# A change to a kernel

A Trainium2 kernel in Tile. Each change is traced through the code before it is run; then its result is given, and at the end why.

## The inputs

From the reference program:

~~~python
D_MODEL = 1024
BATCH = 1
SEQ = 1024
DEPTH = 2
GRID_W = 64
CTX_LEN = 256
HEAD_DIM = 64
N_Q_HEADS = 8
N_KV_HEADS = 2
Q_GROUP = N_Q_HEADS // N_KV_HEADS
ATTN_WIDTH = N_Q_HEADS * HEAD_DIM
KV_WIDTH = N_KV_HEADS * HEAD_DIM
CHUNK = 128
N_SG_GROUPS = 4
SG_WIDTH = D_MODEL - ATTN_WIDTH
SG_GROUP_DIM = SG_WIDTH // N_SG_GROUPS
IN_WIDTH = ATTN_WIDTH + 2 * KV_WIDTH + 2 * SG_WIDTH
Q_BLOCK = 128
ROPE_THETA = 10000.0
AXIS_ROPE_DIM = HEAD_DIM // 2
CONV_WIDTH = 31
D_FF = ((8 * D_MODEL // 3 + 255) // 256) * 256
N_EVEN = (DEPTH + 1) // 2
N_ODD = DEPTH // 2
EPS = 1e-6
kernel_name = "hybrid_attn_sgmlp_conformer_dit"
_first_inputs = setup_inputs
_narrow_inputs = setup_inputs
~~~

The reference program's inputs, by name, type and shape:

~~~text
x: float32 [1, 1024, 1024]
c: float32 [1, 1024]
ctx: float32 [1, 256, 1024]
c_ctx: float32 [1024]
w_mod: float32 [2, 1024, 6144]
b_mod: float32 [2, 6144]
g_mix: float32 [2, 1024]
g_ffn: float32 [2, 1024]
w_ffn_in: float32 [2, 1024, 5632]
w_ffn_out: float32 [2, 2816, 1024]
w_in: float32 [1, 1024, 1792]
q_gain: float32 [1, 64]
k_gain: float32 [1, 64]
w_sp: float32 [1, 4, 128, 128]
b_sp: float32 [1, 4, 128]
w_out: float32 [1, 1024, 1024]
w_pw1: float32 [1, 1024, 2048]
b_pw1: float32 [1, 2048]
w_dw: float32 [1, 31, 1024]
b_dw: float32 [1, 1024]
ln_g: float32 [1, 1024]
ln_b: float32 [1, 1024]
w_pw2: float32 [1, 1024, 1024]
b_pw2: float32 [1, 1024]
g_final: float32 [1024]
~~~

## The kernel

This version passes the check below.

~~~python
from collections import deque
from contextlib import ExitStack
from itertools import chain
import numpy as np
import concourse.bass as bass
import concourse.tile as tile
from concourse import mybir
from concourse.masks import make_identity
from concourse._compat import with_exitstack
F32 = mybir.dt.float32
F32R = mybir.dt.float32r
AF = mybir.ActivationFunctionType
ALU = mybir.AluOpType
AX = mybir.AxisListType
P = 128
D = 1024
KD = D // P
SEQ = 1024
HALF = 512
NA = 496
NB = SEQ - NA
CTX = 256
NQ = 8
HD = 64
D_FF = 2816
NFF = D_FF // P
NCH = NFF // 2
NKT = (CTX + SEQ) // P
TAPS = 31
PAD = TAPS // 2
EPS = 1e-6
C_C2 = 0
C_BMOD = 16
C_GMIX = C_BMOD + 96
C_GFFN = C_GMIX + 16
C_BPW1 = C_GFFN + 16
C_BPW2 = C_BPW1 + 16
C_BDW = C_BPW2 + 8
C_LNG = C_BDW + 8
C_LNB = C_LNG + 8
C_GFIN = C_LNB + 8
C_WDW = C_GFIN + 8
NCOL = C_WDW + 8 * TAPS
@with_exitstack
def hybrid_kernel(
    ctx: ExitStack,
    tc: tile.TileContext,
    xT: bass.AP,
    ctxT: bass.AP,
    pcol: bass.AP,
    gains: bass.AP,
    bsp: bass.AP,
    rope: bass.AP,
    wspT: bass.AP,
    wm_a: bass.AP,
    wm_b: bass.AP,
    w_in: bass.AP,
    w_out: bass.AP,
    ffn_in: bass.AP,
    ffn_out: bass.AP,
    pw1: bass.AP,
    pw2: bass.AP,
    outT: bass.AP,
):
    nc = tc.nc
    PS = bass.MemoryType.PSUM
    const = ctx.enter_context(tc.tile_pool(name="const", bufs=1))
    small = ctx.enter_context(tc.tile_pool(name="small", bufs=2))
    hpool = ctx.enter_context(tc.tile_pool(name="hpool", bufs=16))
    npool = ctx.enter_context(tc.tile_pool(name="npool", bufs=3))
    xpool = ctx.enter_context(tc.tile_pool(name="xpool", bufs=2))
    blkp = ctx.enter_context(tc.tile_pool(name="blkp", bufs=17))
    wpool = ctx.enter_context(tc.tile_pool(name="wpool", bufs=4))
    rawp = ctx.enter_context(tc.tile_pool(name="rawp", bufs=3))
    pa = ctx.enter_context(tc.tile_pool(name="pa", bufs=6, space=PS))
    pcn = ctx.enter_context(tc.tile_pool(name="pcn", bufs=2, space=PS))
    def htile(name="h", n=HALF):
        return hpool.tile([P, NB], F32, name=name, tag="h")[:, 0:n]
    def ntile(n=HALF, name="n"):
        return npool.tile([P, HALF], F32, name=name, tag="n")[:, 0:n]
    def xtile(n=HALF, name="x"):
        return xpool.tile([P, NB], F32, name=name, tag="x")[:, 0:n]
    def blk(name="blk", dtype=F32R, n=HALF):
        return blkp.tile([P, 2, NB], dtype, name=name, tag="blk")[:, :, 0:n]
    def psa(n=HALF, name="psa"):
        return pa.tile([P, HALF], F32, name=name, tag="a")[:, 0:n]
    def psc(n=HALF, name="psc"):
        return pcn.tile([P, HALF], F32, name=name, tag="c")[:, 0:n]
    def sm(n, tag):
        pool = small if tag in ("nv", "nr", "adr") else small1
        return pool.tile([P, n], F32, name=tag, tag=tag)
    def split(dst_hi, dst_lo, src):
        nc.scalar.activation(dst_hi, src, AF.Copy)
        nc.vector.tensor_tensor(out=dst_lo, in0=src, in1=dst_hi.bitcast(F32), op=ALU.subtract)
    def copy_pool(dst, src):
        nc.gpsimd.tensor_scalar(out=dst, in0=src, scalar1=1.0, scalar2=1.0, op0=ALU.mult, op1=ALU.mult)
    pc = const.tile([P, NCOL], F32, name="pc")
    nc.sync.dma_start(out=pc, in_=pcol)
    ident = const.tile([P, P], F32, name="ident")
    make_identity(nc, ident)
    ones = const.tile([P, P], F32, name="ones")
    nc.vector.memset(ones, 1.0)
    onesd = const.tile([P, P], F32, name="onesd")
    nc.vector.memset(onesd, 1.0 / D)
    mhalf = const.tile([P, 1], F32, name="mhalf")
    nc.vector.memset(mhalf, -0.5)
    mod = const.tile([P, 96], F32, name="mod")
    modc = const.tile([P, 16], F32, name="modc")
    gp = const.tile([P, 40], F32, name="gp")
    SH1, SC1, GT1, SH2, SC2, GT2 = 0, 8, 16, 24, 32, 40
    M1 = 48
    def col(c, n=1):
        return pc[:, c:c + n]
    def rsqrt_small(v, n, tag):
        r = sm(n, tag)
        nc.gpsimd.tensor_tensor(out=r, in0=v, in1=mhalf.broadcast_to([P, n]), op=ALU.pow)
        return r
    def load_raw(src):
        t = rawp.tile([P, 1024], F32, name="raw", tag="raw")
        nc.sync.dma_start(out=t, in_=src)
        return t
    def prep(src):
        out = []
        for j in range(2):
            raw = load_raw(src[:, j * 1024:(j + 1) * 1024])
            w = wpool.tile([P, 2, 1024], F32R, name="w", tag="w")
            split(w[:, 0, :], w[:, 1, :], raw)
            out.append(w)
        return out
    wqueue = deque()
    wready = deque()
    def next_w():
        if not wready:
            wready.append(prep(wqueue.popleft()))
        w = wready.popleft()
        if wqueue:
            wready.append(prep(wqueue.popleft()))
        return w
    def w_rhs(w, k, c0=0, c1=256):
        t = w[k // 4]
        o = (k % 4) * 256
        return t[:, 0, o + c0:o + c1], t[:, 1, o + c0:o + c1]
    def mm3(ps, pairs):
        n = len(pairs) * 3
        i = 0
        for lh, ll, rh, rl in pairs:
            for a, b in ((lh, rh), (lh, rl), (ll, rh)):
                nc.tensor.matmul(out=ps, lhsT=a, rhs=b, start=(i == 0), stop=(i == n - 1))
                i += 1
    def col_sums(out, a):
        nc.tensor.matmul(out=out, lhsT=a, rhs=ones[:, 0:1], start=True, stop=True)
    def rstd_bcast(s, n, scale):
        at = [min(o, n - P) for o in range(0, n, P)]
        nj = len(at)
        ps = psc(nj, "ps_v")
        for j, o in enumerate(at):
            col_sums(ps[:, j:j + 1], s[:, o:o + P])
        v = sm(nj, "nv")
        nc.vector.tensor_scalar(out=v, in0=ps, scalar1=scale, scalar2=EPS, op0=ALU.mult, op1=ALU.add)
        r = rsqrt_small(v, nj, "nr")
        rb = psc(n, "rb")
        for j, o in enumerate(at):
            nc.tensor.matmul(out=rb[:, o:o + P], lhsT=r[:, j:j + 1].broadcast_to([P, P]), rhs=ident, start=True, stop=True)
        return rb
    def sumsq(tiles, n, alloc=ntile):
        s = None
        for t in tiles:
            q = alloc(n, "sq")
            nc.scalar.activation(q, t, AF.Square)
            if s is None:
                s = q
            else:
                nc.vector.tensor_tensor(out=s, in0=s, in1=q, op=ALU.add)
        return s
    xm = [None, None]
    def new_xm(half):
        xm[half] = [blk("xm") for _ in range(KD)]
    def normalize(tiles, n, g, b, outs, inplace):
        rb = rstd_bcast(sumsq(tiles, n), n, 1.0 / D)
        for k, t in enumerate(tiles):
            y = t if inplace else ntile(n, "xh")
            (hi, lo), gk, bk = outs(k), g[:, k:k + 1], b[:, k:k + 1]
            nc.vector.scalar_tensor_tensor(out=y, in0=t, scalar=gk, in1=rb, op0=ALU.mult, op1=ALU.mult)
            nc.scalar.activation(hi, y, AF.Identity, bias=bk)
            nc.vector.scalar_tensor_tensor(out=lo, in0=y, scalar=bk, in1=hi.bitcast(F32), op0=ALU.add, op1=ALU.subtract)
    def normalize_xm(half, tiles, g, b, cs=slice(0, HALF), inplace=False):
        normalize(tiles, cs.stop - cs.start, gp[:, g:g + KD], mod[:, b:b + KD],
                  lambda k: (xm[half][k][:, 0, cs], xm[half][k][:, 1, cs]), inplace)
    def load_pairs(half, k0, n):
        out = []
        for k in range(k0, k0 + n):
            if k % 2 == 0:
                t = blk("xp", F32)
            nc.sync.dma_start(out=t[:, k % 2, :], in_=xT[half, k])
            out.append(t[:, k % 2, :])
        return out
    STAGES = (("u", 0), ("q", 0), ("q", 1), ("u", 1), ("v", 0), ("v", 1))
    s2 = const.tile([P, 16], F32, name="s2")
    nc.scalar.activation(s2, col(C_C2, 16), AF.Silu)
    s2v = s2.rearrange("p (k two) -> p k two", two=2)
    mps = [psa(name="mps") for _ in range(3)]
    macc = [xtile(name="macc") for _ in range(2)]
    def weighted_add(acc, w, cs, first):
        if first:
            nc.vector.tensor_scalar(out=acc, in0=w, scalar1=cs, scalar2=None, op0=ALU.mult)
        else:
            nc.vector.scalar_tensor_tensor(out=acc, in0=w, scalar=cs, in1=acc, op0=ALU.mult, op1=ALU.add)
    xA = []
    for k in range(KD):
        if k < 4:
            ws = []
            for i in range(2):
                t = blk("wma", F32)
                nc.sync.dma_start(out=t, in_=wm_a[k][:, i * 1024:(i + 1) * 1024].rearrange("p (a b) -> p a b", a=2))
                ws += [t[:, 0, :], t[:, 1, :]]
        else:
            t = wpool.tile([P, 2048], F32, name="wma", tag="w")
            nc.sync.dma_start(out=t, in_=wm_a[k])
            ws = [t[:, j * 512:(j + 1) * 512] for j in range(4)]
        if k in (1, 3):
            xA += load_pairs(0, 2 * (k - 1), 4)
        if k == 5:
            wqueue.append(w_in[2])
            wqueue.extend(w_in[{"q": 0, "u": 3, "v": 5}[kind] + g] for kind, g in STAGES)
            wqueue.extend(w_out[g] for _ in range(2) for g in range(4))
        for j in range(3):
            nc.tensor.matmul(out=mps[j][0:2, :], lhsT=s2v[:, k, :], rhs=ws[j], start=(k == 0), stop=(k == KD - 1))
        for e in range(2):
            weighted_add(macc[e], ws[3], s2v[:, k, e:e + 1], k == 0)
        if k == 4:
            rbA = rstd_bcast(sumsq(xA, HALF), HALF, 1.0 / D)
    mcol = psc(32, "mcol")
    for i in range(4):
        for e in range(2):
            col_sums(mcol[:, 24 + 2 * i + e:25 + 2 * i + e], macc[e][:, i * P:(i + 1) * P])
    wready.append(prep(wqueue.popleft()))
    for t in xA:
        nc.vector.tensor_tensor(out=t, in0=t, in1=rbA, op=ALU.mult)
    xc = []
    for j in range(2):
        t = blk("xc", F32)
        nc.sync.dma_start(out=t, in_=ctxT[j])
        xc.append(t)
    xhC = [xc[k // 4][:, (k // 2) % 2, (k % 2) * CTX:(k % 2 + 1) * CTX] for k in range(KD)]
    xB = load_pairs(1, 0, KD)
    def gscale(dst, sc, g):
        nc.vector.scalar_tensor_tensor(out=gp[:, dst:dst + 8], in0=sc, scalar=1.0, in1=col(g, 8),
                                       op0=ALU.add, op1=ALU.mult)
    mrow = []
    for j in range(3):
        t = htile("mrow")
        nc.scalar.activation(t[0:2, :], mps[j][0:2, :], AF.Copy)
        mrow.append(t)
    for i in range(12):
        nc.tensor.transpose(mcol[:, 2 * i:2 * i + 2], mrow[i // 4][0:2, (i % 4) * P:(i % 4 + 1) * P], ident[0:2, 0:2])
    mcv = mcol.rearrange("p (i two) -> p i two", two=2)
    nc.vector.tensor_tensor(out=mod[:, 0:16], in0=mcv[:, :, 0], in1=col(C_BMOD, 16), op=ALU.add)
    nc.vector.tensor_tensor(out=modc, in0=mcv[:, :, 1], in1=col(C_BMOD, 16), op=ALU.add)
    gscale(0, mod[:, 8:16], C_GMIX)
    gscale(8, modc[:, 8:16], C_GMIX)
    adaln_acc = {}
    def adaln_group(g):
        acc = xtile(name="acc")
        for k in range(KD):
            if g < 8:
                w = ntile(name="wmb")
                nc.sync.dma_start(out=w, in_=wm_b[g, k // 4][:, (k % 4) * 512:(k % 4 + 1) * 512])
            elif k % 2 == 0:
                w2 = load_raw(wm_b[g, k // 4][:, (k % 4) * 512:(k % 4 + 2) * 512])
                w = w2[:, 0:512]
            else:
                w = w2[:, 512:1024]
            weighted_add(acc, w, s2v[:, k, 0:1], k == 0)
        adaln_acc[g] = acc
    def adaln_finish(g):
        acc = adaln_acc.pop(g)
        ps = psc(name="adps")
        for j in range(4):
            nc.tensor.transpose(ps[:, j * P:(j + 1) * P], acc[:, j * P:(j + 1) * P], ident)
        o = 16 + 4 * g
        t = sm(4, "adr")
        nc.vector.tensor_reduce(out=t, in_=ps.rearrange("p (j q) -> p j q", q=P), axis=AX.X, op=ALU.add)
        nc.vector.tensor_tensor(out=mod[:, o:o + 4], in0=t, in1=col(C_BMOD + o, 4), op=ALU.add)
    adaln_at = [0]
    def adaln_to(end):
        while adaln_at[0] < min(end, 10):
            g = adaln_at[0]
            if g > 1:
                adaln_finish(g - 2)
            if g < 8:
                adaln_group(g)
            adaln_at[0] += 1
    p1 = ExitStack()
    kvpool = p1.enter_context(tc.tile_pool(name="kvpool", bufs=1))
    tpool = p1.enter_context(tc.tile_pool(name="tpool", bufs=6))
    small1 = p1.enter_context(tc.tile_pool(name="small1", bufs=2))
    def ttile(n, name="t"):
        return tpool.tile([P, 256], F32, name=name, tag="t")[:, 0:n]
    kst1 = kvpool.tile([P, 2, NKT * P], F32R, name="kst1")
    kst2 = kvpool.tile([P, 2, NKT * P], F32R, name="kst2")
    v1 = kvpool.tile([P, NKT * 2, P], F32R, name="v1")
    v2 = kvpool.tile([P, NKT * 2, HD], F32R, name="v2")
    gt = htile("gt")
    nc.sync.dma_start(out=gt[:, 0:256], in_=gains.partition_broadcast(P))
    rt = []
    for i in range(2):
        t = htile("rt")
        nc.sync.dma_start(out=t, in_=rope[i])
        rt.append(t)
    def table(i, g):
        t = htile("tab")
        nc.gpsimd.tensor_tensor(out=t.rearrange("p (t d) -> p t d", d=HD),
                                in0=rt[i].rearrange("p (t d) -> p t d", d=HD),
                                in1=gt[:, g * HD:(g + 1) * HD].unsqueeze(1).broadcast_to([P, 8, HD]), op=ALU.mult)
        return t
    new_xm(0)
    def shift(k):
        g, b, xh = gp[:, k:k + 1], mod[:, SH1 + k:SH1 + k + 1], xA[k]
        if k % 2:
            nc.vector.tensor_scalar(out=xh, in0=xh, scalar1=g, scalar2=b, op0=ALU.mult, op1=ALU.add)
        else:
            tc.keep_in_program_order(nc.scalar.activation(xh, xh, AF.Identity, bias=b, scale=g))
    def parts(k):
        t = xm[0][k]
        tc.keep_in_program_order(nc.scalar.activation(t[:, 0, :], xA[k], AF.Copy))
        nc.vector.tensor_tensor(out=t[:, 1, :], in0=xA[k], in1=t[:, 0, :].bitcast(F32), op=ALU.subtract)
    for k in range(0, KD, 2):
        shift(k)
        shift(k + 1)
        parts(k + 1)
        parts(k)
    kC, kS, qC, qS = table(0, 2), table(1, 3), table(0, 0), table(1, 1)
    xcm = [blk("xcm") for _ in range(4)]
    def xc_dst(k):
        b = xcm[k // 2]
        sl = slice((k % 2) * CTX, (k % 2 + 1) * CTX)
        return b[:, 0, sl], b[:, 1, sl]
    normalize(xhC, CTX, gp[:, 8:16], modc[:, 0:8], xc_dst, True)
    new_xm(1)
    normalize_xm(1, xB, 0, SH1, inplace=True)
    def lat(k, tt):
        b = xm[tt // 4][k]
        sl = slice((tt % 4) * P, (tt % 4 + 1) * P)
        return b[:, 0, sl], b[:, 1, sl]
    def head_norm(ps, nh, sq):
        n = nh * HD
        nc.scalar.activation(sq, ps, AF.Square)
        ss = sm(nh, "ss")
        nc.vector.tensor_reduce(out=ss, in_=sq.rearrange("p (h d) -> p h d", d=HD), axis=AX.X, op=ALU.add)
        v = sm(nh, "hv")
        nc.vector.tensor_scalar(out=v, in0=ss, scalar1=1.0 / HD, scalar2=EPS, op0=ALU.mult, op1=ALU.add)
        r = rsqrt_small(v, nh, "hr")
        qn = ttile(n, "qn")
        for h in range(nh):
            hs = slice(h * HD, (h + 1) * HD)
            nc.scalar.activation(qn[:, hs], ps[:, hs], AF.Copy, scale=r[:, h:h + 1])
        return qn
    def rotate(qn, nh, tC, tS, tt, out):
        cb = tC[:, tt * HD:(tt + 1) * HD].unsqueeze(1).broadcast_to([P, nh, HD])
        sb = tS[:, tt * HD:(tt + 1) * HD].rearrange("p (a two e) -> p a two e", two=2, e=16)
        qv = qn.rearrange("p (h a two e) -> p h a two e", a=2, two=2, e=16)
        tv = out.rearrange("p (h a two e) -> p h a two e", a=2, two=2, e=16)
        for i in range(2):
            nc.gpsimd.tensor_tensor(out=tv[:, :, :, i, :], in0=qv[:, :, :, 1 - i, :],
                                    in1=sb[:, :, i, :].unsqueeze(1).broadcast_to([P, nh, 2, 16]), op=ALU.mult)
        q3 = qn.rearrange("p (h d) -> p h d", d=HD)
        nc.vector.tensor_tensor(out=q3, in0=q3, in1=cb, op=ALU.mult)
        nc.vector.tensor_tensor(out=out, in0=qn, in1=out, op=ALU.add)
    later = deque()
    def flush(n=0):
        while len(later) > n:
            later.popleft()()
    ktps = {}
    def kv_tile(kt):
        ps = psa(256, "kvps")
        if kt < 2:
            pairs = [(*(a[:, kt * P:(kt + 1) * P] for a in xc_dst(k)), *w_rhs(wkv, k)) for k in range(KD)]
        else:
            pairs = [(*lat(k, kt - 2), *w_rhs(wkv, k)) for k in range(KD)]
        mm3(ps, pairs)
        for j in range(2):
            split(v1[:, kt * 2 + j, 0:HD], v2[:, kt * 2 + j, :], ps[:, 128 + j * HD:128 + (j + 1) * HD])
        kr = ttile(128, "kr")
        kn = head_norm(ps[:, 0:128], 2, kr)
        if kt < 2:
            nc.vector.tensor_tensor(out=kr.rearrange("p (h d) -> p h d", d=HD),
                                    in0=kn.rearrange("p (h d) -> p h d", d=HD),
                                    in1=gt[:, 2 * HD:3 * HD].unsqueeze(1).broadcast_to([P, 2, HD]), op=ALU.mult)
        else:
            rotate(kn, 2, kC, kS, kt - 2, kr)
        def turn():
            kts = (0, 1) if kt < 2 else (2, 3, 4, 5) if kt < 6 else (6, 7, 8, 9)
            pos = kt - kts[0]
            n = len(kts) * P
            if pos == 0:
                ktps[kts] = psc(n, "ktp")
            ktp = ktps[kts]
            nc.tensor.transpose(ktp[:, pos * P:(pos + 1) * P], kr, ident)
            if kt != kts[-1]:
                return
            o = kts[0] * P
            for j in range(2):
                src = ktp[j * HD:(j + 1) * HD, :]
                hi = kst1[0:HD, j, o:o + n]
                split(hi, kst1[HD:P, j, o:o + n], src)
                nc.gpsimd.tensor_scalar(out=kst2[0:HD, j, o:o + n], in0=hi.bitcast(F32), scalar1=1.0, scalar2=1.0,
                                        op0=ALU.mult, op1=ALU.mult)
        later.append(turn)
        flush(2)
    ut = {}
    def su_half(g, wsu, half):
        for j in range(2):
            ps = psa(name="ups")
            mm3(ps, [(*w_rhs(wsu, k, j * P, (j + 1) * P), xm[half][k][:, 0, :], xm[half][k][:, 1, :])
                     for k in range(KD)])
            u = htile("u")
            nc.scalar.activation(u, ps, AF.Gelu_apprx_tanh)
            ut[2 * g + j, half] = u
    for j in range(2):
        copy_pool(kst2[HD:HD + 1, j, :].rearrange("p (a b) -> p a b", b=P),
                  ones[0:1, :].unsqueeze(1).broadcast_to([1, NKT, P]))
    copy_pool(v1[:, :, HD:P], ones[:, 0:HD].unsqueeze(1).broadcast_to([P, NKT * 2, HD]))
    LAG = 5
    AP = (3, 4, 6, 7, 8, 8, 8)
    VB = 4
    wkv = next_w()
    for kt in range(2, 6):
        kv_tile(kt)
    flush()
    for kt in range(0, 2):
        kv_tile(kt)
    flush()
    wu = next_w()
    su_half(0, wu, 0)
    for kt in range(6, 10):
        kv_tile(kt)
    flush()
    qr = [htile("qr") for _ in range(8)]
    def q_tile(g, tt, wq):
        ps = psa(256, "qps")
        mm3(ps, [(*lat(k, tt), *w_rhs(wq, k)) for k in range(KD)])
        out = qr[tt][:, g * 256:(g + 1) * 256]
        qn = head_norm(ps, 4, out)
        rotate(qn, 4, qC, qS, tt, out)
    bspt = htile("bspt")
    nc.sync.dma_start(out=bspt, in_=bsp.partition_broadcast(P))
    wspt = htile("wspt")
    nc.sync.dma_start(out=wspt, in_=wspT)
    cat = [[None] * KD, [None] * KD]
    sgt = {}
    mixes = {}
    def sv_tile(g, tt, wsv):
        ps = psa(256, "vps")
        mm3(ps, [(*lat(k, tt), *w_rhs(wsv, k)) for k in range(KD)])
        gv = ttile(256, "gv")
        nc.scalar.activation(gv, ps, AF.Gelu_apprx_tanh)
        mv = sm(4, "mv")
        for j in range(2):
            st = sm(6, "st")
            nc.vector.bn_stats(out=st, in_=gv[:, j * P:(j + 1) * P])
            nc.vector.bn_aggr(out=mv[:, 2 * j:2 * j + 2], in_=st)
        va = sm(2, "va")
        nc.vector.tensor_scalar(out=va, in0=mv.rearrange("p (j two) -> p j two", two=2)[:, :, 1], scalar1=EPS,
                                scalar2=None, op0=ALU.add)
        r = rsqrt_small(va, 2, "vr")
        for j in range(2):
            nc.vector.tensor_scalar(out=gv[:, j * P:(j + 1) * P], in0=gv[:, j * P:(j + 1) * P],
                                    scalar1=mv[:, 2 * j:2 * j + 1], scalar2=r[:, j:j + 1],
                                    op0=ALU.subtract, op1=ALU.mult)
        def mix():
            half, o = tt // 4, (tt % 4) * P
            if tt % 4 == 0:
                mixes[g, half] = [psa(name="mix") for _ in range(2)]
            mx = mixes[g, half]
            for j in range(2):
                gi = 2 * g + j
                nc.tensor.matmul(out=mx[j][:, o:o + P], lhsT=gv[:, j * P:(j + 1) * P],
                                 rhs=wspt[:, gi * P:(gi + 1) * P], start=True, stop=True)
            if tt % 4 < 3:
                return
            sgt[half, g] = blk("sg", F32) if half else \
                rawp.tile([P, 1024], F32, name="sg", tag="raw").rearrange("p (a b) -> p a b", a=2)
            for j in range(2):
                gi = 2 * g + j
                t = sgt[half, g][:, j, :]
                nc.vector.tensor_tensor(out=t.rearrange("p (m q) -> p m q", q=P),
                                        in0=mx[j].rearrange("p (m q) -> p m q", q=P),
                                        in1=bspt[:, gi * P:(gi + 1) * P].unsqueeze(1).broadcast_to([P, 4, P]),
                                        op=ALU.add)
                nc.gpsimd.tensor_tensor(out=t, in0=t, in1=ut.pop((gi, half)), op=ALU.mult)
        later.append(mix)
        flush(2)
    pin = tc.keep_in_program_order
    def q_prep(half, pair):
        tp = psc(name="qtp")
        for j in range(4):
            pin(nc.tensor.transpose(tp[:, j * P:(j + 1) * P], qr[half * 4 + j][:, pair * P:(pair + 1) * P], ident))
        out = []
        for e in range(2):
            b = blk("qst")
            src = tp[e * HD:(e + 1) * HD, :]
            split(b[0:HD, 0, :], b[0:HD, 1, :], src)
            nc.scalar.activation(b[HD:P, 0, :], src, AF.Copy)
            out.append(b)
        return out
    def idle(n):
        for _ in range(n):
            yield
    I1 = 10
    I2 = 2
    I4 = 2
    def q_max(b, h):
        kv = h // 4
        mp = sm(12, "mp")
        for j in range(4):
            for s, (o, n) in enumerate(((0, 512), (512, 512), (1024, 256))):
                ps = psc(n, "mx")
                pin(nc.tensor.matmul(out=ps, lhsT=b[:, 0, j * P:(j + 1) * P], rhs=kst1[:, kv, o:o + n],
                                 start=True, stop=True))
                nc.vector.tensor_reduce(out=mp[:, 3 * j + s:3 * j + s + 1], in_=ps, axis=AX.X, op=ALU.max)
                yield
        m = sm(4, "m")
        nc.vector.tensor_reduce(out=m, in_=mp.rearrange("p (j s) -> p j s", s=3), axis=AX.X, op=ALU.max)
        yield from idle(I2)
        ps = psc(name="mrow_ps")
        for j in range(4):
            pin(nc.tensor.transpose(ps[0:1, j * P:(j + 1) * P], m[:, j:j + 1], ident))
        nc.scalar.activation(b[HD:HD + 1, 1, :], ps[0:1, :], AF.Copy, scale=-1.0)
    def probs(b, h, kt):
        kv = h // 4
        st = psa(name="st")
        ks = slice(kt * P, (kt + 1) * P)
        pin(nc.tensor.matmul(out=st, lhsT=kst1[:, kv, ks], rhs=b[:, 0, :], start=True, stop=False))
        pin(nc.tensor.matmul(out=st, lhsT=kst2[0:HD + 1, kv, ks], rhs=b[0:HD + 1, 1, :], start=False, stop=True))
        p = htile("p")
        nc.scalar.activation(p, st, AF.Exp, scale=HD ** -0.5)
        t = blk("pb")
        if kt % 2:
            nc.scalar.activation(t[:, 0, :], p, AF.Copy)
        else:
            nc.gpsimd.tensor_scalar(out=t[:, 0, :], in0=p, scalar1=1.0, scalar2=1.0, op0=ALU.mult, op1=ALU.mult)
        eng = nc.gpsimd if kt % 5 in (1, 3) else nc.vector
        eng.tensor_tensor(out=t[:, 1, :], in0=p, in1=t[:, 0, :].bitcast(F32), op=ALU.subtract)
        return t
    def weigh(o, t, h, kt):
        vi = kt * 2 + h // 4
        pin(nc.tensor.matmul(out=o, lhsT=v1[:, vi, :], rhs=t[:, 0, :], start=(kt == 0), stop=False))
        pin(nc.tensor.matmul(out=o[0:HD, :], lhsT=v2[:, vi, :], rhs=t[:, 0, :], start=False, stop=False))
        pin(nc.tensor.matmul(out=o, lhsT=v1[:, vi, :], rhs=t[:, 1, :], start=False, stop=(kt == NKT - 1)))
    units = [(half, pair, e) for half in range(2) for pair in range(4) for e in range(2)]
    qb = {}
    prepped = set()
    def prep_unit(i):
        if i >= len(units):
            return
        half, pair, e = units[i]
        if e == 0:
            qb[half, pair, 0], qb[half, pair, 1] = q_prep(half, pair)
            yield from idle(I1)
        yield from q_max(qb[units[i]], 2 * pair + e)
        prepped.add(i)
        if e:
            yield from idle(I4)
    DEEP = 2
    bg = chain(*(prep_unit(n) for n in range(DEEP)))
    adaln_to(AP[0])
    for kind, g in STAGES[:4]:
        if kind == "u":
            if g == 0:
                su_half(0, wu, 1)
            else:
                w = next_w()
                for half in range(2):
                    su_half(g, w, half)
        else:
            w = next_w()
            for tt in range(8):
                q_tile(g, tt, w)
        adaln_to(AP[1 + STAGES.index((kind, g))])
    wv = [next_w(), next_w()]
    for half in range(2):
        for g in range(2):
            for tt in range(4 * half, 4 * half + 4):
                sv_tile(g, tt, wv[g])
                for _ in range(VB):
                    next(bg, None)
            if half == 0:
                adaln_to(AP[5 + g])
    flush()
    def finish_pair(half, pair, ot, rs):
        rr = ntile(name="rr")
        nc.scalar.activation(rr, rs, AF.Ln)
        nc.scalar.activation(rr, rr, AF.Exp, scale=-1.0)
        nc.gpsimd.tensor_tensor(out=rs, in0=rs, in1=rr, op=ALU.mult)
        nc.gpsimd.tensor_scalar(out=rs, in0=rs, scalar1=-1.0, scalar2=2.0, op0=ALU.mult, op1=ALU.add)
        nc.gpsimd.tensor_tensor(out=rr, in0=rr, in1=rs, op=ALU.mult)
        nc.gpsimd.tensor_tensor(out=ot, in0=ot, in1=rr, op=ALU.mult)
        cat[half][pair] = ot
    tc.keep_in_program_order(nc.scalar.preload_act_table_set("natural_log_exp_and_others"))
    for _ in bg:
        pass
    steps = [(i, kt) for i in range(len(units)) for kt in range(NKT)]
    pend = deque()
    bg = chain(*(prep_unit(n) for n in range(DEEP, len(units))))
    fin = deque()
    for n in range(len(steps) + LAG):
        if n < len(steps):
            i, kt = steps[n]
            while i not in prepped:
                next(bg)
            half, pair, e = units[i]
            pend.append(probs(qb[units[i]], 2 * pair + e, kt))
            next(bg, None)
        if fin:
            fin.popleft()()
        if n % 18 == 10:
            adaln_to(AP[6] + 1 + n // 18)
        if n < LAG:
            next(bg, None)
            continue
        i, kt = steps[n - LAG]
        half, pair, e = units[i]
        if kt == 0:
            o = psa(name="o")
            if e == 0:
                ot, rs = htile("ot"), htile("rs")
        weigh(o, pend.popleft(), 2 * pair + e, kt)
        next(bg, None)
        if kt < NKT - 1:
            continue
        qb.pop(units[i])
        nc.scalar.activation(ot[e * HD:(e + 1) * HD, :], o[0:HD, :], AF.Copy)
        nc.scalar.activation(rs[e * HD:(e + 1) * HD, :], o[HD:P, :], AF.Copy)
        if e == 1:
            fin.append(lambda *a, f=(half, pair, ot, rs): finish_pair(*f))
    for f in fin:
        f()
    gscale(16, mod[:, SC2:SC2 + 8], C_GFFN)
    hT = [[None] * KD, [None] * KD]
    def res_evac(half, gate, cs=slice(0, HALF), via=()):
        def f(d, ps):
            h = hT[half][d][:, cs]
            gc = mod[:, gate + d:gate + d + 1]
            if d in via:
                t = ftile(cs.stop - cs.start, "ev")
                nc.scalar.activation(t, ps, AF.Copy, scale=gc)
                nc.vector.tensor_tensor(out=h, in0=t, in1=h, op=ALU.add)
            else:
                nc.vector.scalar_tensor_tensor(out=h, in0=ps, scalar=gc, in1=h, op0=ALU.mult, op1=ALU.add)
        return f
    for half in range(2):
        cat[half][4:] = [sgt[half, f // 2][:, f % 2, :] for f in range(4)]
        for k in (4, 5, 6, 7, 0, 1, 2, 3):
            b = blk("cat")
            split(b[:, 0, :], b[:, 1, :], cat[half][k])
            cat[half][k] = b
        for k in range(KD):
            t = htile("h")
            nc.sync.dma_start(out=t, in_=xT[half, k])
            hT[half][k] = t
    p1.close()
    fpool = ctx.enter_context(tc.tile_pool(name="fpool", bufs=3, reuse_waits="tile"))
    def ftile(n=HALF, name="f"):
        return fpool.tile([P, HALF], F32, name=name, tag="f")[:, 0:n]
    actx = ExitStack()
    actp = actx.enter_context(tc.tile_pool(name="actp", bufs=8, reuse_waits="tile"))
    def wout_step(g, half):
        def run(w):
            ev = res_evac(half, GT1)
            for j in range(2):
                ps = psa(name="wo")
                mm3(ps, [(*w_rhs(w, k, j * P, (j + 1) * P), cat[half][k][:, 0, :], cat[half][k][:, 1, :])
                         for k in range(KD)])
                ev(2 * g + j, ps)
        return "queued", run
    A = ((0, 0, HALF),)
    B = ((1, 0, HALF),)
    acts = {}
    def ffn_in_step(l, t, pieces, alloc):
        def run(w):
            for half, c0, c1 in pieces:
                cs = slice(c0, c1)
                for i in range(2):
                    ps = psa(c1 - c0, "gu")
                    mm3(ps, [(w[i][:, 0, k * P:(k + 1) * P], w[i][:, 1, k * P:(k + 1) * P], xm[half][k][:, 0, cs],
                              xm[half][k][:, 1, cs]) for k in range(KD)])
                    if i == 0:
                        sg = ftile(c1 - c0, "silu")
                        nc.scalar.activation(sg, ps, AF.Silu)
                nc.vector.tensor_tensor(out=sg, in0=ps, in1=sg, op=ALU.mult)
                if (t, half) not in acts:
                    acts[t, half] = alloc()
                a = acts[t, half]
                split(a[:, 0, cs], a[:, 1, cs], sg)
        return ffn_in[l, t], run
    NB0 = 3
    PAIRS = [(2 * c, 2 * c + 1) for c in range(NB0)]
    FOURS = [tuple(range(t, t + 4)) for t in range(2 * NB0, NFF, 4)]
    def ffn_out_steps(l, ts, pieces, gate, via):
        nt = len(ts)
        nd = 16 // nt
        def step(j):
            def run(w):
                for half, c0, c1 in pieces:
                    cs = slice(c0, c1)
                    ev = res_evac(half, gate, cs, via)
                    for e in range(nd):
                        ps = psa(c1 - c0, "fo")
                        pairs = []
                        for i, t in enumerate(ts):
                            o = i * nd + e
                            lhs = w[o // 8]
                            ls = slice((o % 8) * P, (o % 8 + 1) * P)
                            a = acts[t, half]
                            pairs.append((lhs[:, 0, ls], lhs[:, 1, ls], a[:, 0, cs], a[:, 1, cs]))
                        mm3(ps, pairs)
                        ev(j * nd + e, ps)
                if j == KD // nd - 1:
                    for half in {p[0] for p in pieces}:
                        for t in ts:
                            del acts[t, half]
            return ffn_out[l, ts[0] // 2 + j], run
        return [step(j) for j in range(KD // nd)]
    def ffn_steps(l, plan, gate, alloc, via=()):
        out, prev = [], []
        for ts, pieces in plan:
            lag = min(LAGF[len(ts)], len(ts))
            out += [ffn_in_step(l, t, pieces, alloc) for t in ts[:lag]] + prev
            out += [ffn_in_step(l, t, pieces, alloc) for t in ts[lag:]]
            prev = ffn_out_steps(l, ts, pieces, gate, via)
        return out + prev
    LAGF = {2: 2, 4: 1}
    def run_steps(steps):
        wqueue.extend(st[0] for st in steps if st[0] is not None and not isinstance(st[0], str))
        for src, fn in steps:
            if src is None:
                fn()
            else:
                fn(next_w())
    def call(fn, *a):
        return None, lambda: fn(*a)
    AHEAD = 1500
    def ahead(fn, *a):
        def run():
            with tc.high_priority(offset=AHEAD):
                fn(*a)
        return None, run
    def pool_act():
        return actp.tile([P, 2, HALF], F32R, name="act", tag="act")
    def norm(half, g, b, pieces):
        xm[half] = [blk("xm", n=pieces[-1][2]) for _ in range(KD)]
        for _, c0, c1 in pieces:
            normalize_xm(half, [t[:, c0:c1] for t in hT[half]], g, b, slice(c0, c1))
    dram = ctx.enter_context(tc.tile_pool(name="spill", bufs=1, space=bass.MemoryType.DRAM))
    spill = [dram.tile([P, SEQ], F32, name=f"spill{d}") for d in range(KD)]
    def norm_spill(half):
        for d in range(KD):
            nc.sync.dma_start(out=spill[d][:, half * HALF:(half + 1) * HALF], in_=hT[half][d])
        new_xm(half)
        normalize_xm(half, [t[:, :] for t in hT[half]], 24, M1 + SH1, inplace=True)
    def reload(half):
        o, n = half * NA, NB if half else NA
        hT[half] = []
        for d in range(KD):
            t = htile("h", n)
            nc.sync.dma_start(out=t, in_=spill[d][:, o:o + n])
            hT[half].append(t)
    def adaln_step(i):
        if i < 12:
            adaln_group(8 + i)
        if i > 0:
            adaln_finish(7 + i)
        if i == 12:
            gscale(24, mod[:, M1 + SC1:M1 + SC1 + 8], C_GMIX + 8)
            gscale(32, mod[:, M1 + SC2:M1 + SC2 + 8], C_GFFN + 8)
    steps = [wout_step(g, 0) for g in range(4)] + [ahead(norm, 0, 16, SH2, A)]
    steps += [wout_step(g, 1) for g in range(4)] + [ahead(norm, 1, 16, SH2, B)]
    s0 = ffn_steps(0, [(c, A + B) for c in PAIRS] + [(c, A) for c in FOURS], GT2, pool_act)
    for i, st in enumerate(s0):
        steps.append(st)
        if i % 2 == 1 and i // 2 <= 12:
            steps.append(call(adaln_step, i // 2))
    run_steps(steps)
    actx.close()
    glu, glus = [None, None], [ExitStack(), ctx]
    def open_glu(half):
        n = (PAD + HALF, 2 * PAD + NB)[half]
        pool = glus[half].enter_context(tc.tile_pool(name=f"glu{half}", bufs=1, side=("right", "left")[half], reuse_waits="tile"))
        glu[half] = [pool.tile([P, n], F32, name=f"glu{half}{c}") for c in range(KD)]
        for g in glu[half]:
            nc.gpsimd.memset(g[:, n - PAD:n] if half else g[:, 0:PAD], 0.0)
    accp = ctx.enter_context(tc.tile_pool(name="accp", bufs=1, reuse_waits="tile"))
    conv = [None, None]
    NP = 5
    def taps(c, half):
        n = NB if half else NA
        out = htile("conv", n)
        conv[half].append(out)
        nd = TAPS - NP
        g = glu[half][c]
        def wc(t):
            return col(C_WDW + c * TAPS + t)
        for t in range(nd, TAPS):
            if t == nd:
                pacc = accp.tile([P, NB], F32, name="pacc", tag="pacc")[:, 0:n]
                nc.scalar.activation(pacc, g[:, t:t + n], AF.Copy, scale=wc(t))
            else:
                tmp = xtile(n, "ptmp")
                nc.scalar.activation(tmp, g[:, t:t + n], AF.Copy, scale=wc(t))
                nc.gpsimd.tensor_tensor(out=pacc, in0=pacc, in1=tmp, op=ALU.add)
        for t in range(nd):
            if t == 0:
                nc.vector.tensor_scalar(out=out, in0=g[:, t:t + n], scalar1=wc(t), scalar2=col(C_BDW + c),
                                        op0=ALU.mult, op1=ALU.add)
            else:
                nc.vector.scalar_tensor_tensor(out=out, in0=g[:, t:t + n], scalar=wc(t), in1=out,
                                               op0=ALU.mult, op1=ALU.add)
        if NP:
            nc.vector.tensor_tensor(out=out, in0=out, in1=pacc, op=ALU.add)
    def convolve(half):
        conv[half] = []
        for c in range(KD):
            taps(c, half)
    def pw1_step(c, half):
        def run(w):
            pss = []
            for i in range(2):
                ps = psa(name="pw1")
                mm3(ps, [(w[i][:, 0, k * P:(k + 1) * P], w[i][:, 1, k * P:(k + 1) * P], xm[half][k][:, 0, :],
                          xm[half][k][:, 1, :]) for k in range(KD)])
                pss.append(ps)
            sg = ftile(name="sig")
            nc.scalar.activation(sg, pss[1], AF.Sigmoid, bias=col(C_BPW1 + 8 + c))
            o = HALF - NA + PAD if half else PAD
            nc.vector.scalar_tensor_tensor(out=glu[half][c][:, o:o + HALF], in0=pss[0], scalar=col(C_BPW1 + c),
                                           in1=sg, op0=ALU.add, op1=ALU.mult)
            if half:
                nc.scalar.activation(glu[1][c][:, 0:o], glu[0][c][:, NA:NA + o], AF.Copy)
        return pw1[c], run
    sw = [None, None]
    def ln_swish(half, pieces):
        sw[half] = [blk("sw", n=NB if half else NA) for _ in range(KD)]
        for _, c0, c1 in pieces:
            ln_piece(half, c0, c1)
    def ln_piece(half, c0, c1):
        n = c1 - c0
        tl = [conv[half][c][:, c0:c1] for c in range(KD)]
        s = ntile(n, "lns")
        nc.vector.tensor_tensor(out=s, in0=tl[0], in1=tl[1], op=ALU.add)
        for c in range(2, KD):
            nc.vector.tensor_tensor(out=s, in0=s, in1=tl[c], op=ALU.add)
        mb = psc(n, "mb")
        nc.tensor.matmul(out=mb, lhsT=onesd, rhs=s, start=True, stop=True)
        for c in range(KD):
            nc.vector.tensor_tensor(out=tl[c], in0=tl[c], in1=mb, op=ALU.subtract)
        q = sumsq(tl, n)
        rb = rstd_bcast(q, n, 1.0 / D)
        for c in range(KD):
            nc.vector.tensor_tensor(out=tl[c], in0=tl[c], in1=rb, op=ALU.mult)
            nc.scalar.activation(tl[c], tl[c], AF.Silu, scale=col(C_LNG + c), bias=col(C_LNB + c))
            b = sw[half][c]
            split(b[:, 0, c0:c1], b[:, 1, c0:c1], tl[c])
    def pw2_step(g, pieces):
        def run(w):
            for half, c0, c1 in pieces:
                cs = slice(c0, c1)
                for j in range(2):
                    d = 2 * g + j
                    ps = psa(c1 - c0, "pw2")
                    mm3(ps, [(*w_rhs(w, k, j * P, (j + 1) * P), sw[half][k][:, 0, cs], sw[half][k][:, 1, cs])
                             for k in range(KD)])
                    t = ftile(c1 - c0, "pw2t")
                    nc.scalar.activation(t, ps, AF.Identity, bias=col(C_BPW2 + d))
                    h = hT[half][d][:, cs]
                    nc.vector.scalar_tensor_tensor(out=h, in0=t, scalar=mod[:, M1 + GT1 + d:M1 + GT1 + d + 1], in1=h,
                                                   op0=ALU.mult, op1=ALU.add)
        return pw2[g], run
    latex = ExitStack()
    latep = [None]
    def open_late():
        latep[0] = latex.enter_context(tc.tile_pool(name="latep", bufs=5, reuse_waits="tile"))
    def late_act():
        return latep[0].tile([P, 2, HALF], F32R, name="act", tag="act")
    act1p = [None]
    def open_act1():
        glus[0].close()
        act1p[0] = ctx.enter_context(tc.tile_pool(name="act1p", bufs=5, side="right", reuse_waits="tile"))
    def act1():
        return act1p[0].tile([P, 2, NA], F32R, name="act", tag="act")
    def blk_act_b():
        return blk("act", n=NB)
    A2 = ((0, 0, NA),)
    B2 = ((1, 0, NB // 2), (1, NB // 2, NB))
    BUSY = (0, 2, 4)
    open_glu(0)
    open_late()
    late = ffn_steps(0, [(c, B) for c in FOURS], GT2, late_act, BUSY)
    steps = late[0:2] + [ahead(norm_spill, 0)] + late[2:3]
    steps += [pw1_step(c, 0) for c in range(KD)]
    steps += late[3:]
    steps += [call(convolve, 0), ahead(ln_swish, 0, A2)]
    steps += [call(latex.close), call(open_glu, 1), ahead(norm_spill, 1), call(reload, 0)]
    steps += [pw2_step(g, A2) for g in range(4)]
    steps += [pw1_step(c, 1) for c in range(KD)]
    steps += [ahead(norm, 0, 32, M1 + SH2, A2)]
    steps += [call(open_act1)]
    steps += ffn_steps(1, [(c, A2) for c in FOURS], M1 + GT2, act1, BUSY)
    steps += [call(convolve, 1), ahead(ln_swish, 1, B2), call(reload, 1)]
    steps += [pw2_step(g, B2) for g in range(4)]
    steps += [ahead(norm, 1, 32, M1 + SH2, B2)]
    steps += ffn_steps(1, [(c, A2) for c in PAIRS], M1 + GT2, act1)
    steps += ffn_steps(1, [(c, B2) for c in FOURS + PAIRS], M1 + GT2, blk_act_b)
    run_steps(steps)
    def final_scale(half, c0, c1):
        with tc.high_priority(offset=AHEAD):
            return rstd_bcast(sumsq([t[:, c0:c1] for t in hT[half]], c1 - c0, ftile if c0 else ntile), c1 - c0, 1.0 / D)
    def final_out(rb, half, c0, c1, ks):
        o, n = half * NA + c0, c1 - c0
        for k in ks:
            t = blk("fin", F32, n)
            for e in range(2):
                tc.keep_in_program_order(nc.vector.scalar_tensor_tensor(
                    out=t[:, e, :], in0=hT[half][k + e][:, c0:c1], scalar=col(C_GFIN + k + e), in1=rb,
                    op0=ALU.mult, op1=ALU.mult))
            nc.sync.dma_start(out=outT[k:k + 2, :, o:o + n].rearrange("k p n -> p k n"), in_=t)
    final_out(final_scale(*A2[0]), *A2[0], range(0, KD, 2))
    first = final_scale(*B2[0])
    final_out(first, *B2[0], range(0, 2, 2))
    last = final_scale(*B2[1])
    final_out(first, *B2[0], range(2, KD, 2))
    final_out(last, *B2[1], range(0, KD, 2))
def _layout(x, c, ctx, c_ctx, w_mod, b_mod, g_mix, g_ffn, w_ffn_in, w_ffn_out, w_in, q_gain, k_gain, w_sp, b_sp,
            w_out, w_pw1, b_pw1, w_dw, b_dw, ln_g, ln_b, w_pw2, b_pw2, g_final):
    f = np.ascontiguousarray
    def cols(v):
        return np.asarray(v).reshape(-1, P).T
    xT = f(np.asarray(x)[0].reshape(2, HALF, KD, P).transpose(0, 2, 3, 1))
    ctxT = f(np.asarray(ctx)[0].reshape(CTX, 2, 2, 2, P).transpose(1, 4, 2, 3, 0).reshape(2, P, 2, 2 * CTX))
    c2 = np.stack([cols(np.asarray(c)[0]), cols(c_ctx)], axis=2).reshape(P, 16)
    pcol = f(np.concatenate(
        [c2, cols(b_mod), cols(g_mix), cols(g_ffn), cols(b_pw1), cols(b_pw2), cols(b_dw), cols(ln_g), cols(ln_b),
         cols(g_final), np.asarray(w_dw)[0].reshape(TAPS, KD, P).transpose(2, 1, 0).reshape(P, KD * TAPS)], axis=1))
    sw = np.arange(HD).reshape(2, 2, 16)[:, ::-1].reshape(HD)
    qg, kg = np.asarray(q_gain)[0], np.asarray(k_gain)[0]
    gains = f(np.concatenate([qg, qg[sw], kg, kg[sw]]))
    bsp = f(np.asarray(b_sp)[0].reshape(-1))
    inv = np.float32(10000.0) ** (-np.arange(0, 32, 2, dtype=np.float32) / np.float32(32))
    tok = np.arange(SEQ)
    ar = (tok // 64).astype(np.float32)[:, None] * inv
    ac = (tok % 64).astype(np.float32)[:, None] * inv
    tC = np.concatenate([np.cos(ar), np.cos(ar), np.cos(ac), np.cos(ac)], axis=1)
    tS = np.concatenate([-np.sin(ar), np.sin(ar), -np.sin(ac), np.sin(ac)], axis=1)
    rope = f(np.stack([tC, tS]).reshape(2, 8, P, HD).transpose(0, 2, 1, 3).reshape(2, P, 8 * HD))
    wspT = f(np.asarray(w_sp)[0].transpose(2, 0, 1).reshape(P, 4 * P))
    wm = np.asarray(w_mod)
    wm_a = f(wm[0][:, 0:2048].reshape(KD, P, 2048))
    rest = np.concatenate([wm[0][:, 2048:], wm[1]], axis=1)
    wm_b = f(rest.reshape(2, 4, P, 20, 512).transpose(3, 0, 2, 1, 4).reshape(20, 2, P, 2048))
    def by_cols(w, n):
        w = np.asarray(w)
        return f(w.reshape(KD, P, n, 256).transpose(2, 1, 0, 3).reshape(n, P, 2048))
    def gated(w, n):
        w = np.asarray(w)
        return w.reshape(KD, P, 2, n, P).transpose(3, 1, 2, 0, 4).reshape(n, P, 2048)
    ffi = f(np.stack([gated(w, NFF) for w in np.asarray(w_ffn_in)]))
    wo = np.asarray(w_ffn_out)
    pairs = wo[:, :6 * P].reshape(2, 3, 2, P, D).transpose(0, 1, 3, 2, 4).reshape(2, 3, P, 2048)
    fours = wo[:, 6 * P:].reshape(2, 4, 4, P, 2, D // 2).transpose(0, 1, 4, 3, 2, 5).reshape(2, 8, P, 2048)
    ffo = f(np.concatenate([pairs, fours], axis=1))
    return dict(xT=xT, ctxT=ctxT, pcol=pcol, gains=gains, bsp=bsp, rope=rope, wspT=wspT, wm_a=wm_a, wm_b=wm_b,
                w_in=by_cols(np.asarray(w_in)[0], 7), w_out=by_cols(np.asarray(w_out)[0], 4), ffn_in=ffi,
                ffn_out=ffo, pw1=f(gated(np.asarray(w_pw1)[0], 8)), pw2=by_cols(np.asarray(w_pw2)[0], 4))
def kernel(**inputs):
    import concourse.bacc as _bacc
    import concourse.tile as _tile
    from concourse import mybir as _mybir
    from concourse.bass_utils import run_bass_kernel_spmd as _run
    nc = _bacc.Bacc("TRN2", target_bir_lowering=False, num_devices=1)
    arrays, args = {}, []
    for name, a in _layout(**inputs).items():
        arrays[f"in_{name}_dram"] = a
        args.append(nc.dram_tensor(f"in_{name}_dram", a.shape, _mybir.dt.from_np(a.dtype), kind="ExternalInput").ap())
    out = nc.dram_tensor("out_0_dram", (KD, P, SEQ), _mybir.dt.float32, kind="ExternalOutput").ap()
    with _tile.TileContext(nc, schedule_with_timeline_sim=True) as tc:
        hybrid_kernel(tc, *args, out)
    r = _run(nc, [arrays], core_ids=[0])
    got = np.asarray(r.results[0]["out_0_dram"])
    return np.ascontiguousarray(got.transpose(2, 0, 1).reshape(1, SEQ, D))
~~~

## The check

Each version is built for the chip and then run in the instruction-level simulator with its race detector on. The run must end, and the outputs must be finite and agree with the reference within bounds. A version can fail by a data race, a semaphore race, a deadlock, NaN or inf, wrong values, a read of memory that it has not written, or a refusal by the build. The simulator fills memory that was never written with NaN and refuses most reads of bytes that still belong to an earlier tile. Tile gives a tile its slot at its first write; tiles of one tag take their slots in the order in which the code first writes them, while other ready work may be reordered; a deadlock over slots is found when the kernel is built.

## Change 1, to the kernel above

~~~diff
--- before.py
+++ after.py
@@ -506,19 +506,21 @@
     def idle(n):
         for _ in range(n):
             yield
-    I1 = 10
+    I1 = 6
     I2 = 2
-    I4 = 2
+    I4 = 0
     def q_max(b, h):
         kv = h // 4
         mp = sm(12, "mp")
         for j in range(4):
             for s, (o, n) in enumerate(((0, 512), (512, 512), (1024, 256))):
-                ps = psc(n, "mx")
+                ps = psa(n, "mx") if s == 2 else psc(n, "mx")
                 pin(nc.tensor.matmul(out=ps, lhsT=b[:, 0, j * P:(j + 1) * P], rhs=kst1[:, kv, o:o + n],
                                  start=True, stop=True))
                 nc.vector.tensor_reduce(out=mp[:, 3 * j + s:3 * j + s + 1], in_=ps, axis=AX.X, op=ALU.max)
                 yield
+                if (3 * j + s) % 4 == 3:
+                    yield
         m = sm(4, "m")
         nc.vector.tensor_reduce(out=m, in_=mp.rearrange("p (j s) -> p j s", s=3), axis=AX.X, op=ALU.max)
         yield from idle(I2)
~~~

### Trace

1. The diff, in order.
- `I1` 10 → 6: idle yields after `q_prep` in `prep_unit`.
- `I4` 2 → 0: idle yields after an odd unit.
- In `q_max`, the s == 2 tile "mx" (256 columns) moves from tag "c" (`pcn`, 2 banks) to tag "a" (`pa`, 6 banks).
- An extra `yield` follows indices 3, 7 and 11 of 3j+s.

2. Yield counts. An even unit had 10+12+2 = 24 and an odd unit 12+2+2 = 16, a pair 40. Now an even unit has 6+15+2 = 23 and an odd unit 15+2+0 = 17, again 40. The main loop calls `next(bg)` twice per step over 20 steps per pair, which is 40, so the pace is kept.

3. Operand legality. `psa(256)` is `pa.tile([P, HALF], F32)[:, 0:256]`, one bank. The matmul writes all 256 columns with `start=True, stop=True`, and `tensor_reduce` on VectorE reads exactly those. It has one PSUM input. The Trainium skill, "PSUM — Partial Sum Buffer", allows a VectorE instruction at most one tensor input from PSUM and states that the first-matmul flag clears bits only in its own bank. A separate tile means no open group such as "o" is disturbed. PSUM stays at 6+2 = 8 banks.

4. Can tag "a" run out in the `sv_tile` phase? There are 16 calls with `VB = 4`, so 64 `next` calls against 40 yields for units 0 and 1.
- Call 1 emits `q_prep(0, 0)`. Calls 1-6 are idle, and call 7 emits index 0.
- Index 2 is call 9, after the third `sv_tile` (g0, tt2). Index 5 is call 13, index 8 is call 17, index 11 is call 20.
- Unit 1 starts at call 24, with "a" tiles at calls 26, 30, 34 and 37.

`mixes[g, half]` takes two "a" tiles, first written in the mix of tt%4 == 0 and released by the adds in the mix of tt%4 == 3. The queue `later` is in order, so mix (g0, tt3) is emitted before mix (g1, tt4·half). At any program point, at most two "a" tiles have readers still to be emitted. Each "vps" is read by the Gelu directly after `mm3`, and each new "mx" by `tensor_reduce` on the next line. Two held plus one new is 3 of 6, so every slot wait points back to instructions already emitted.

5. Can tag "a" run out in the attention loop? "st" is read by `activation(p, st, AF.Exp...)` within `probs`. "o" is first written at kt == 0 and copied out at kt == 9 (n = 14 for unit 0), before the next "o" at n = 15. One tile is held, leaving five for "st" and "mx". The `pin` on the mx matmul orders it on TensorE. Its slot depends on earlier Exp, reduce or copy instructions, whose matmuls come earlier in the pinned order, so no cycle forms through "a".

6. Do the shifted yields change pressure on "blk" (17 slots)? The two "qst" tiles are taken in `q_prep`, at the first call of a pair. At n = 0 the main-loop chain starts unit 2 on call 1 in both versions. The pair ends after 40 yields, so call 41 emits unit 3's tail and unit 4's `q_prep`. With `I4 = 2` the old tail came at call 39 and `q_prep` also at call 41, which is n = 20. Is there forcing by `while i not in prepped`? Unit 2 is prepped at call 24 (n = 11) and needed at n = 20. Unit 3 is prepped at call 41 (n = 20) and needed at n = 30. The last pair starts at call 81+160−40 = 201 (n = 100) and unit 15 is ready at call 241 (n = 120), needed at n = 150. No forcing occurs.

7. Correction to step 6: units 14 and 15 are the seventh pair of the chain, starting at call 241 (n = 120). Unit 14 is prepped at call 264 (n = 131) and needed at n = 140. Unit 15 is prepped at call 281 (n = 140) and needed at n = 150. The margin holds, and the positions of "qst" allocation match the old ones.

8. Who writes row HD of `b[:, 1]` before `probs` reads `b[0:HD + 1, 1, :]`? The last line of `q_max`, which precedes `prepped.add(i)`. For unit 1, call 41 falls inside the 64 calls. `idle(0)` yields nothing and ends the generator. All twelve columns of `mp` are still written before `m` is reduced.

9. Tag "c" now carries fewer tiles. "mx", "qtp", "mrow_ps" and "adps" each have their readers emitted without a yield in between, so two slots suffice wherever `adaln_to` falls. `mp` and `m` have two slots each and their readers lie within the same unit.

10. Weighing. The arithmetic is unchanged, and only emission positions and one PSUM tag move. The riskiest new access is the "mx" tile in tag "a" beside the held mix pair or "o". It is closed by `nc.vector.tensor_reduce(out=mp[...], in_=ps, ...)`, which follows before the yield and frees the slot. The version is expected to pass.

Verdict before the run: it passes the check (chance of passing: 91 in 100).

### Result

The version deadlocked.

~~~text
DeadlockException: Deadlock detected!
Tile w_2137 (needed by I-2138, InstActivation from kernel.py::93) is waiting for a slot of tag 'w' (without tag= or offset=, a tile's tag is its name) of pool 'wpool' (bufs=4); all of that tag's slots are held by w_1976, w_1981, w_2127, w_2132.
Tile qst_2194 (needed by I-2195, InstActivation from kernel.py::93) is waiting for a slot of tag 'blk' of pool 'blkp' (bufs=17); all of that tag's slots are held by qst_2190, xm_305, xm_306, xm_307, xm_308, xm_309, xm_310, xm_311, xm_312, xm_406, xm_407, xm_408, xm_409, xm_410, xm_411, xm_412, xm_413.
If the tiles on a line above must be live at the same time, raise bufs= for their tag or give some of them another tag.
  line 986, in kernel: with _tile.TileContext(nc, schedule_with_timeline_sim=True) as tc:
~~~

## Trying a fix

The message says the second "qst" of a pair, `qst_2194`, waits for one of 17 "blk" slots, held by `qst_2190` and sixteen "xm" tiles. `xm[0]` is last read by the eighth `sv_tile` (g1, tt3). Unit 1 reads the second "qst"; with the new yields its index 0 is call 24 and index 2 is call 26, after the seventh `sv_tile`. Change 1 moved index 2 to tag "a", so the eighth "vps", also "a", must be first written after it. The ring is: second "qst", `xm[0]` release, eighth "vps", unit 1's "mx", second "qst". Before, those "mx" tiles were all in "c". `w_2137` likely only waits behind the stuck `sv_tile` reads. A repair must keep unit 1's "mx" out of "a" there; gating the line keeps the move for later units.

~~~diff
--- before.py
+++ after.py
@@ -515,5 +515,5 @@
         for j in range(4):
             for s, (o, n) in enumerate(((0, 512), (512, 512), (1024, 256))):
-                ps = psa(n, "mx") if s == 2 else psc(n, "mx")
+                ps = psa(n, "mx") if s == 2 and len(prepped) >= DEEP else psc(n, "mx")
                 pin(nc.tensor.matmul(out=ps, lhsT=b[:, 0, j * P:(j + 1) * P], rhs=kst1[:, kv, o:o + n],
                                  start=True, stop=True))
~~~

Units 0 and 1 run with fewer than two entries in `prepped`, so every "mx" of theirs is in tag "c" and no "vps" stands behind one. Units 2 to 15 keep the move, after all `sv_tile` calls are emitted. The risk is a further ring in the attention loop, but "o" holds one of six "a" slots, and "blk" carries about 12 of 17 tiles at a pair's start. No tag "c" tile stands before an `xm[0]` reader and waits on it. Chance of passing: 88 in 100.

The patched version passed the check.

The run confirms that the gate on `len(prepped) >= DEEP` breaks the ring; the patched version was not run on a chip. It cures the fault for the check and gives up the move of index 2, 5, 8 and 11 to tag "a" for units 0 and 1 only. The forecast's "No tag "c" tile stands before an `xm[0]` reader and waits on it" is false: unit 1's index 0, at call 24, does both, but no `xm[0]` reader needs tag "c". The try's "A repair must keep unit 1's "mx" out of "a" there" is too strict: a repair has to cut the ring at any one link, and emitting unit 1's index 2 after the eighth `sv_tile` would cut it too.

## Why change 1 failed

The deciding rule comes from the check's statement, not from a skill page: tiles of one tag are first written in code order, while other ready work may be reordered.

Before the change, 'blk' was overfilled in the same way. Unit 1's "mx" tiles stood in tag "c", whose order says nothing about a "vps", and the "vps" matmuls carry no `pin`, so they could overtake the stalled "mx". The message names no PSUM tile; that link is derived from the code and supported by the passing run.

On a chip. The build stops while the instructions are being ordered, so no program exists and nothing reaches a chip.

The trace in hindsight. Step 4 went wrong. It placed unit 1's "a" tile at call 26 correctly, then closed with "every slot wait points back to instructions already emitted". It counted only the holders of "a" and assumed that the operand `b` of the "mx" matmul was already written.

Step 6 asked about "blk" but ran only the attention loop, never the `sv_tile` phase. The printed code gives the count: `new_xm(0)` and `new_xm(1)` take 16 tiles and `q_prep` takes 2, which is 18 against `bufs=17`.

Step 9 concludes that two slots of "c" suffice, and the patched version passes with the "mx" tiles of units 0 and 1 added there. Its reason is weak, because emission is not execution: the readers of "qtp" for e == 1 stall on the missing "qst" slot, so "qtp" holds one "c" slot until an `xm` tile is released. Step 10 repeats the slip of step 4: `tensor_reduce` frees the slot only after the "mx" matmul has run. The yield counts of steps 2, 4 and 7 are right, and step 7 had already corrected step 6's figures for the last pair.

To carry over. When a tile moves to another tag, check whether each operand of its first writer already has a slot at that point in the code. If one waits for a release that depends on a later-written tile of the new tag, the write order of that tag closes a cycle, however many of its slots are free.
